# Final LayerNorm rows: centring and gamma on Vector, scaling by the inverse deviation on Scalar, software-pipelined by one row

A Trainium2 kernel in raw Bass, reviewed for correctness before it was run.

## The reference

~~~python
import jax, jax.numpy as jnp
from jax import lax
import numpy as np
D_MODEL = 1024
BATCH = 1
SEQ = 1024
DEPTH = 1
HEAD_DIM = 64
N_Q_HEADS = D_MODEL // HEAD_DIM
N_KV_HEADS = N_Q_HEADS // 4
GQA_GROUP = N_Q_HEADS // N_KV_HEADS
ATTN_WIDTH = N_Q_HEADS * HEAD_DIM
KV_WIDTH = N_KV_HEADS * HEAD_DIM
WINDOW = 128
BLOCK = 128
CONV_WIDTH = D_MODEL
CONV_K = 3
D_FF = -(-8 * D_MODEL // (3 * 256)) * 256
SPLIT_SIZES = (ATTN_WIDTH, KV_WIDTH, KV_WIDTH, CONV_WIDTH, CONV_WIDTH, CONV_WIDTH, D_MODEL, D_MODEL)
IN_WIDTH = sum(SPLIT_SIZES)
SPLIT_POINTS = np.cumsum(SPLIT_SIZES)[:-1].tolist()
ALPHA = (2.0 * DEPTH) ** 0.25
BETA = (8.0 * DEPTH) ** -0.25
LN_EPS = 1e-5
NEG_INF = -1e30
kernel_name = "hybrid_shortconv_swa_sink_alibi_deepnorm"
def layer_norm(x, g, b):
    xf = x.astype(jnp.float32)
    mu = jnp.mean(xf, axis=-1, keepdims=True)
    var = jnp.mean(jnp.square(xf - mu), axis=-1, keepdims=True)
    y = (xf - mu) * lax.rsqrt(var + LN_EPS) * g.astype(jnp.float32) + b.astype(jnp.float32)
    return y.astype(x.dtype)
def alibi_slopes(n_heads):
    return np.array([2.0 ** (-8.0 * (i + 1) / n_heads) for i in range(n_heads)], dtype=np.float32)
def short_conv_mixer(b_gate, c_gate, h, conv_w):
    u = c_gate * h
    rhs = conv_w[:, None, :].astype(u.dtype)
    y = lax.conv_general_dilated(u, rhs, window_strides=(1,), padding=[(CONV_K - 1, 0)],
                                 dimension_numbers=('NWC', 'WIO', 'NWC'),
                                 feature_group_count=CONV_WIDTH)
    return b_gate * y
def sliding_window_attention(q, k, v, sinks):
    bsz, seq = q.shape[0], q.shape[1]
    nblk = seq // BLOCK
    qb = q.reshape(bsz, nblk, BLOCK, N_KV_HEADS, GQA_GROUP, HEAD_DIM)
    def band(t):
        tb = t.reshape(bsz, nblk, BLOCK, N_KV_HEADS, HEAD_DIM)
        prev = jnp.pad(tb[:, :-1], ((0, 0), (1, 0), (0, 0), (0, 0), (0, 0)))
        return jnp.concatenate([prev, tb], axis=2)
    kb, vb = band(k), band(v)
    scores = jnp.einsum('bnqkgd,bnskd->bnkgqs', qb, kb).astype(jnp.float32) * (HEAD_DIM ** -0.5)
    qi = np.arange(BLOCK)[:, None]
    kj = np.arange(2 * BLOCK)[None, :]
    dist = BLOCK + qi - kj
    in_window = (dist >= 0) & (dist < WINDOW)
    key_pos = (np.arange(nblk)[:, None] - 1) * BLOCK + np.arange(2 * BLOCK)[None, :]
    valid = in_window[None] & (key_pos >= 0)[:, None, :]
    slopes = alibi_slopes(N_Q_HEADS).reshape(N_KV_HEADS, GQA_GROUP)
    bias = -slopes[:, :, None, None] * np.abs(dist).astype(np.float32)[None, None]
    scores = jnp.where(valid[None, :, None, None], scores + bias, NEG_INF)
    sink = sinks.astype(jnp.float32).reshape(N_KV_HEADS, GQA_GROUP)[:, :, None, None]
    m = jnp.maximum(jnp.max(scores, axis=-1, keepdims=True), sink)
    p = jnp.exp(scores - m)
    probs = p / (jnp.sum(p, axis=-1, keepdims=True) + jnp.exp(sink - m))
    out = jnp.einsum('bnkgqs,bnskd->bnqkgd', probs.astype(v.dtype), vb)
    return out.reshape(bsz, seq, ATTN_WIDTH)
def setup_inputs(seed: int = 0) -> dict:
    key = jax.random.key(seed)
    ks = jax.random.split(key, 13)
    f32 = jnp.float32
    x = jax.random.normal(ks[0], (BATCH, SEQ, D_MODEL), f32)
    w_in = jax.random.normal(ks[1], (DEPTH, D_MODEL, IN_WIDTH), f32) * D_MODEL ** -0.5
    conv_w = jax.random.normal(ks[2], (DEPTH, CONV_K, CONV_WIDTH), f32) * CONV_K ** -0.5
    attn_sinks = jax.random.normal(ks[3], (DEPTH, N_Q_HEADS), f32) * 0.5
    w_out = jax.random.normal(ks[4], (DEPTH, D_MODEL, D_MODEL), f32) * (D_MODEL ** -0.5 * BETA)
    ln1_g = 1.0 + 0.02 * jax.random.normal(ks[5], (DEPTH, D_MODEL), f32)
    ln1_b = 0.02 * jax.random.normal(ks[6], (DEPTH, D_MODEL), f32)
    w_gate = jax.random.normal(ks[7], (DEPTH, D_MODEL, D_FF), f32) * D_MODEL ** -0.5
    w_up = jax.random.normal(ks[8], (DEPTH, D_MODEL, D_FF), f32) * D_MODEL ** -0.5
    w_down = jax.random.normal(ks[9], (DEPTH, D_FF, D_MODEL), f32) * (D_FF ** -0.5 * BETA)
    ln2_g = 1.0 + 0.02 * jax.random.normal(ks[10], (DEPTH, D_MODEL), f32)
    ln2_b = 0.02 * jax.random.normal(ks[11], (DEPTH, D_MODEL), f32)
    return {"x": x, "w_in": w_in, "conv_w": conv_w, "attn_sinks": attn_sinks, "w_out": w_out,
            "ln1_g": ln1_g, "ln1_b": ln1_b, "w_gate": w_gate, "w_up": w_up, "w_down": w_down,
            "ln2_g": ln2_g, "ln2_b": ln2_b}
def reference(x, w_in, conv_w, attn_sinks, w_out, ln1_g, ln1_b, w_gate, w_up, w_down, ln2_g, ln2_b):
    bsz, seq = x.shape[0], x.shape[1]
    for l in range(DEPTH):
        proj = jnp.einsum('bsd,de->bse', x, w_in[l])
        q, k, v, cb, cc, ch, g_conv, g_attn = jnp.split(proj, SPLIT_POINTS, axis=-1)
        y_conv = short_conv_mixer(cb, cc, ch, conv_w[l])
        y_attn = sliding_window_attention(q, k, v, attn_sinks[l])
        merged = jax.nn.sigmoid(g_conv) * y_conv + jax.nn.sigmoid(g_attn) * y_attn
        mix = jnp.einsum('bse,ed->bsd', merged, w_out[l])
        x = layer_norm(ALPHA * x + mix, ln1_g[l], ln1_b[l])
        hid = jax.nn.silu(jnp.einsum('bsd,df->bsf', x, w_gate[l])) * jnp.einsum('bsd,df->bsf', x, w_up[l])
        ffn = jnp.einsum('bsf,fd->bsd', hid, w_down[l])
        x = layer_norm(ALPHA * x + ffn, ln2_g[l], ln2_b[l])
    return x.reshape(bsz, seq, D_MODEL)
_drawn_inputs = setup_inputs
def setup_inputs(seed=0):
    import zlib
    import numpy as np
    out = dict(_drawn_inputs(seed))
    spreads = {}
    factors = {'attn_sinks': 7.906, 'ln2_g': 2.923, 'ln2_b': 2.83}
    for name, (base, spread) in spreads.items():
        noise = np.random.default_rng([zlib.crc32(name.encode()), seed]).standard_normal(out[name].shape)
        drawn = base * np.exp(spread * noise) if base else spread * noise
        out[name] = __import__('jax').numpy.asarray(drawn.astype(out[name].dtype))
    for name, factor in factors.items():
        out[name] = (out[name] * factor).astype(out[name].dtype)
    return out
~~~

## The kernel before

This version passed the check below.

Parts that the change does not touch are left out, as marked.

~~~python
from contextlib import ExitStack
import numpy as np
import concourse.bass as bass
from concourse import mybir
F32 = mybir.dt.float32
F32R = mybir.dt.float32r
ALU = mybir.AluOpType
ACT = mybir.ActivationFunctionType
AX_X = mybir.AxisListType.X
P = 128
D = 1024
S = 1024
DT = D // P
HALF = 512
HD = 64
NQ, NKV = 16, 4
G = NQ // NKV
NB = S // P
DFF = 2816
FT = DFF // P
NG = FT // 2
ALPHA = 2.0 ** 0.25
EPS = 1e-5
NEG = -1e30
SCALE = HD ** -0.5
COL_Q, COL_K, COL_V = 0, D, D + NKV * HD
COL_CB = COL_V + NKV * HD
COL_CC, COL_CH, COL_GC, COL_GA = (COL_CB + D * n for n in (1, 2, 3, 4))
PRO_TILES = 4
TILES = [("q", 0), ("q", 1), ("ga", 0), ("ga", 1)] + [(x, j) for j in (0, 1) for x in ("cc", "ch", "gc", "cb")]
PRO_UNITS = [(0, 0), (1, 0), (0, 1), (1, 1), (2, 0), (2, 1), (3, 0), (3, 1)]
NT = len(TILES)
IN_TILES = PRO_TILES + NKV * NT
OUT_TILES = 2 * DT
COLS = {"q": COL_Q, "ga": COL_GA, "cc": COL_CC, "ch": COL_CH, "cb": COL_CB, "gc": COL_GC}
# ... lines 36 to 48 left out
STEPS = head_schedule()
WARM = [26, 4, 4, 4, 0]
LAST = [("unit", 0), ("rows", 0), ("unit", 1), ("silu", 0), ("rows", 1), ("unit", 2), ("rows", 2), ("unit", 3),
        ("silu", 1)] + [("rows", i) for i in range(3, NB)]
SOFT = 8
def turned(n, kb):
    return 0 if n == 0 else 2 * n - 1 + kb
NTURN = 2 * NB - 1
def build(nc, x, w_in, conv_w, sinks, w_out, ln1_g, ln1_b, w_gate, w_up, w_down, ln2_g, ln2_b, out):
    ctx = ExitStack()
    with ctx:
        def sem(name):
            return ctx.enter_context(nc.semaphore(name))
        def sb(stack, name, shape, dt=F32):
            return stack.enter_context(nc.sbuf_tensor(name, shape, dt))
# ... lines 64 to 136 left out
        ps = ctx.enter_context(nc.psum_tensor("ps", [P, 8, HALF], F32))
        SCORE, TURN, OUT = 3, 5, 7
# ... lines 139 to 143 left out
        x_turned, x_hi_s, x_lo_s = sem("x_turned"), sem("x_hi_done"), sem("x_lo_done")
        w_hi_s, w_lo_s = sem("w_hi_done"), sem("w_lo_done")
        unit_s = sem("unit_done")
        k_copied, v_copied, v_turned, v_kept = sem("k_copied"), sem("v_copied"), sem("v_turned"), sem("v_kept")
        prep_act, prep_dve = sem("head_prep_act"), sem("head_prep_dve")
        q_hi_s, q_lo_s = sem("q_hi_done"), sem("q_lo_done")
        ga_s, cc_s, gc_s = sem("ga_tanh_done"), sem("cc_copied"), sem("gc_tanh_done")
        conv_s = sem("conv_step")
        scores_s, soft_s, exp_s = sem("scores_done"), sem("softmax_step"), sem("exp_done")
        turn_s, pt_hi_s, pt_lo_s = sem("probs_turned"), sem("pt_hi_done"), sem("pt_lo_done")
        values_s, olo_s, o_s = sem("values_done"), sem("o_lo_copied"), sem("o_step")
        merge_s = sem("merge_done")
        m_hi_s, m_lo_s, xsum_s = sem("m_hi_done"), sem("m_lo_done"), sem("x_sum_done")
        out_s, res_s = sem("out_unit_done"), sem("res_tile_done")
        acc_s, cen_s, sq_s = sem("channel_sum_step"), sem("centred"), sem("squared")
        even_s, odd_s, stat_s = sem("even_squares_step"), sem("odd_squares_step"), sem("stat_done")
        std_s, inv_s, norm_s = sem("std_done"), sem("inverse_done"), sem("normalised")
        n_hi_s, n_lo_s, scaled_s = sem("norm_hi_done"), sem("norm_lo_done"), sem("residual_scaled")
        fw_in = [sem(f"ffn_w_landed{i}") for i in range(6)]
        fw_hi_s, fw_lo_s = sem("ffn_w_hi_done"), sem("ffn_w_lo_done")
        f_s, d_s = sem("gate_up_unit_done"), sem("down_unit_done")
        silu_s, hid_s, add_s = sem("silu_act_step"), sem("hidden_step"), sem("down_added")
        rows_in = sem("ln2_rows_in")
        ot_s, bn_s, std2_s, inv2_s = sem("rows_turned"), sem("row_stats_step"), sem("row_std_done"), sem("row_inverse_done")
        rcen_s, rgam_s, rout_s = sem("rows_centred"), sem("rows_scaled"), sem("rows_done")
        last_s = sem("last_half_row_done")
        stored = [sem(f"stored{i}") for i in range(4)]
        block = ctx.enter_context(nc.Block())
        def half(h):
            return slice(h * HALF, (h + 1) * HALF)
        def blk(n):
            return slice(n * P, (n + 1) * P)
        def fp(ap):
            return ap.bitcast(F32)
        def unit_bank(u):
            return u % 3
        def consumed(k, u):
            kind, j = TILES[u // 2]
            h = u % 2
            if kind == "q":
                return q_lo_s, 8 * k + 4 * j + 2 * h + 2
            if kind == "ga":
                return ga_s, 4 * k + 2 * j + h + 1
            if kind == "cc":
                return cc_s, 4 * k + 2 * j + h + 1
            if kind == "gc":
                return gc_s, 4 * k + 2 * j + h + 1
            return conv_s, 24 * k + 12 * j + (4 * h + 1 if kind == "ch" else 11 + h)
        def ffn_raw(s):
# ... lines 193 to 207 left out
        OB = 4
        MEAN, VAR, INV = 6, 7, 5
        ROW_BANKS = [4, 6, 4, 6, 0, 2, 4, 6]
        def row_out(i):
            return raw_b[:, i % 4].rearrange("p t c -> p (t c)") if i % 4 < 2 else raw_d[:, i % 4 - 2]
        def row_banks(i):
            return ps[:, ROW_BANKS[i]:ROW_BANKS[i] + 2, :]
        @block.sync
# ... lines 216 to 273 left out
        def _(pool):
# ... lines 275 to 297 left out
            def merge(k, h):
                pool.wait_ge(conv_s, k * 24 + (23 + h))
                pool.wait_ge(o_s, k * (3 * NB) + (3 * NB // 2) * (h + 1))
                both = res[:, bass.ds(k * 2, 2), half(h)]
                pool.tensor_tensor(both, both, tga[:, :, half(h)], ALU.add).then_inc(merge_s, 1)
            with pool.Fori(0, NKV) as k:
                for i in range(NT):
# ... lines 305 to 311 left out
            def channel_sum(q, m):
# ... lines 313 to 319 left out
                else:
                    pool.wait_ge(acc_s, 7 * q + m - 1)
                pool.tensor_tensor(acc[:], first, res[:, m, half(q)], ALU.add).then_inc(acc_s, 1)
            def even_squares(q):
                for m in (2, 4, 6):
                    pool.wait_ge(sq_s, 8 * q + m + 1)
                    if m > 2:
                        pool.wait_ge(even_s, 3 * q + m // 2 - 1)
                    pool.tensor_tensor(sq_acc[:, 0], sq_acc[:, 0], sq[:, 0], ALU.add).then_inc(even_s, 1)
            def out_low_part(v):
                pool.wait_ge(w_hi_s, IN_TILES + v + 1)
# ... lines 331 to 335 left out
                out_low_part(v)
            even_squares(0)
            for v in (12, 13):
                out_low_part(v)
            ffn_low_part(0, 0)
            for v in range(3):
                channel_sum(1, v)
            out_low_part(14)
            channel_sum(1, 3)
            out_low_part(15)
            channel_sum(1, 4)
            ffn_low_part(0, 1)
            channel_sum(1, 5)
            ffn_low_part(0, 2)
            channel_sum(1, 6)
            channel_sum(1, 7)
            ffn_low_part(0, 3)
            even_squares(1)
            ffn_low_part(0, 4)
            ffn_low_part(0, 5)
            with pool.Fori(1, NG) as g:
                for s in range(6):
                    ffn_low_part(g, s)
            pool.wait_ge(rows_in, 32)
            for i in range(NB):
                cols = slice(0, HALF if i == NB - 1 else D)
                pool.wait_ge(rgam_s, i + 1)
                pool.tensor_tensor(row_out(i)[:, cols], row_out(i)[:, cols], ln2_rows[:, 1, cols],
                                   ALU.add).then_inc(rout_s, 1)
        @block.scalar
        def _(act):
            def high_part(landed, slot, free, count):
                act.wait_ge(w_in_s[slot], landed)
                if free is not None:
                    act.wait_ge(free, count)
                act.activation(w_hi[:, slot], raw[:, slot], ACT.Copy).then_inc(w_hi_s, 1)
            def x_high(i):
                act.wait_ge(x_turned, i + 1)
                st, cg = i // 2, i % 2
                act.activation(act_hi[:, 4 * cg:4 * cg + 4, blk(st)],
                               ps[:, 4 + i % 4, :].rearrange("p (c s) -> p c s", c=4), ACT.Copy).then_inc(x_hi_s, 1)
            for i in range(16):
                x_high(i)
                if i == 1:
                    high_part(16, 0, None, 0)
                if i == 7:
                    high_part(16, 1, None, 0)
            for n, (t, h) in enumerate(PRO_UNITS):
                act.wait_ge(unit_s, n + 1)
                bank = ps[:, unit_bank(n + 1), :]
                if t < 2:
                    if n >= 2:
                        act.wait_ge(v_turned, n - 1)
                    act.activation(yc[:, half(n % 2)], bank, ACT.Copy).then_inc(v_copied, 1)
                else:
                    j = t - 2
                    for e in range(2):
                        for to in range(2):
                            act.activation(res[to * HD:(to + 1) * HD, 2 * (2 * j + e), half(h)],
                                           bank[e * HD:(e + 1) * HD, :], ACT.Copy).then_inc(k_copied, 1)
                if (t, h) in ((0, 1), (1, 1), (2, 1)):
                    high_part(16 * ((t + 2) // 2 + 1), t % 2, unit_s, n + 1)
            act.wait_ge(v_kept, 8)
            act.wait_ge(k_copied, 16)
            with act.Fori(0, NKV) as k:
                high_part(k * (16 * NT // 2) + 16 * ((PRO_TILES + 1) // 2 + 1), 1, unit_s,
                          k * (2 * NT) + 2 * PRO_TILES)
                act.activation(ks_hi[:], res[:, bass.ds(k * 2, 1), :].rearrange("p a s -> p (a s)"), ACT.Copy).then_inc(prep_act, 1)
                act.activation(vs[:, :, 0:HD],
                               res[:, bass.ds(k * 2 + 1, 1), 0:NB * HD].rearrange("p a (b d) -> p (a b) d", b=NB),
                               ACT.Copy).then_inc(prep_act, 1)
                for step, n in STEPS:
                    if step == "unit":
# ... lines 409 to 412 left out
                        if kind in ("q", "ga", "cc", "gc"):
                            act.wait_ge(unit_s, done)
                        if kind == "q":
                            for e in range(2):
                                rows = slice(e * HD, (e + 1) * HD)
                                act.activation(q_st[rows, 2 * j + e, half(h)], bank[rows, :],
                                               ACT.Copy).then_inc(q_hi_s, 1)
                        elif kind == "ga":
                            act.activation(tga[:, j, half(h)], bank, ACT.Tanh, scale=0.5).then_inc(ga_s, 1)
                        elif kind == "cc":
                            if j:
                                act.wait_ge(conv_s, k * 24 + 12)
                            act.activation(ccs[:, half(h)], bank, ACT.Copy).then_inc(cc_s, 1)
                        elif kind == "gc":
                            if j:
                                act.wait_ge(conv_s, k * 24 + 10)
                            act.activation(tgc[:, half(h)], bank, ACT.Tanh, scale=0.5).then_inc(gc_s, 1)
                        if h == 1 and n < 2 * NT - 1:
                            i = n // 2
# ... lines 432 to 439 left out
                    elif step == "turn":
                        for kb in range(1 if n == 0 else 0, 2):
                            i = k * NTURN + (turned(n, kb) + 1)
                            act.wait_ge(turn_s, i)
                            act.activation(pt_hi[:, kb], ps[:, TURN + kb, :], ACT.Copy).then_inc(pt_hi_s, 1)
                    else:
                        act.wait_ge(values_s, k * NB + (n + 1))
                        if n:
                            act.wait_ge(o_s, k * (3 * NB) + 3 * n)
                        act.activation(o_lo[:], ps[HD:P, OUT, :], ACT.Copy).then_inc(olo_s, 1)
                act.wait_ge(merge_s, k * 2 + 1)
            def mixer_high(h, m):
                act.activation(m_hi[h][:, m], res[:, m, half(h)], ACT.Copy, scale=0.5).then_inc(m_hi_s, 1)
            act.wait_ge(merge_s, 2 * NKV - 1)
            for m in range(DT):
# ... lines 455 to 459 left out
            def ffn_high_part(g, s, free, count):
                act.wait_ge(fw_in[s], (g + 1) * 16)
                act.wait_ge(free, count)
                act.activation(ffn_hi(s), ffn_raw(s), ACT.Copy).then_inc(fw_hi_s, 1)
            def squares(q, ms=range(DT)):
                for m in ms:
# ... lines 466 to 470 left out
            def root(q):
                act.wait_ge(stat_s, 3 * q + 2)
                act.activation(std[:], ps[:, VAR, 0:4], ACT.Sqrt, bias=eps[:]).then_inc(std_s, 1)
            def norm_high(q, ms):
                for m in ms:
                    act.wait_ge(norm_s, 8 * q + m + 1)
                    act.activation(act_hi[:, m, half(q)], res[:, m, half(q)], ACT.Identity,
                                   bias=lnb[:, m:m + 1]).then_inc(n_hi_s, 1)
            def out_high_part(v):
                act.wait_ge(w_in_s[v % 2], 16 * ((IN_TILES + v) // 2 + 1))
                act.wait_ge(out_s, out_slot_free(v))
                act.activation(out_hi(v), raw[:, v % 2], ACT.Copy).then_inc(w_hi_s, 1)
            act.wait_ge(params_in, 16 * 6)
            out_high_part(2)
# ... lines 485 to 501 left out
            def silu(g, h, t):
                act.wait_ge(f_s, g * 8 + (4 * h + 2 * t + 1))
                if h:
                    act.wait_ge(hid_s, g * 12 + (3 * t + 1))
                act.activation(tanh_g[:, t], ps[:, 2 * t, :], ACT.Tanh, scale=0.5).then_inc(silu_s, 1)
                act.wait_ge(hid_s, g * 12 + (6 * h + 3 * t + 2))
                act.activation(hid_hi[:, t, half(h)], hid[:, t], ACT.Copy, scale=0.5).then_inc(silu_s, 1)
            squares(1)
            silu(0, 0, 0)
            root(1)
            norm_high(1, range(DT))
            silu(0, 0, 1)
            ffn_high_part(0, 4, out_s, OUT_TILES)
            ffn_high_part(0, 5, out_s, OUT_TILES)
            with act.Fori(0, NG - 1) as g:
                silu(g, 1, 0)
                silu(g, 1, 1)
                for s in range(4):
                    ffn_high_part(g + 1, s, f_s, g * 8 + 8)
                for s in (4, 5):
                    ffn_high_part(g + 1, s, d_s, g * 16 + 16)
                act.wait_ge(hid_s, g * 12 + 12)
                silu(g + 1, 0, 0)
                silu(g + 1, 0, 1)
            def row_centre(i):
                act.wait_ge(bn_s, 4 * i + 3)
                act.activation(std2[:, i % 2:i % 2 + 1], mv[:, i % 2, 1:2], ACT.Sqrt, bias=eps[:]).then_inc(std2_s, 1)
                act.wait_ge(bn_s, 4 * i + 4)
                if i >= 4:
                    act.wait_ge(stored[i % 4], 16 * (i // 4))
                for bs in ((0, 2),) if i < NB - 1 else ((0, 1), (1, 2)):
                    cols = slice(bs[0] * HALF, bs[1] * HALF)
                    act.activation(row_out(i)[:, cols].rearrange("p (b s) -> p b s", s=HALF),
                                   row_banks(i)[:, bs[0]:bs[1]], ACT.Identity,
                                   bias=neg_mean[:, i % 2:i % 2 + 1]).then_inc(rcen_s, 1)
            for step, n in LAST:
                if step == "silu":
                    silu(NG - 1, 1, n)
                elif step == "rows":
                    row_centre(n)
        @block.vector
        def _(dve):
            dve.wait_ge(tables, 13)
            for i in range(16):
                dve.wait_ge(x_hi_s, i + 1)
                st, cg = i // 2, i % 2
                dst = (slice(None), slice(4 * cg, 4 * cg + 4), blk(st))
                dve.tensor_tensor(act_lo[dst], ps[:, 4 + i % 4, :].rearrange("p (c s) -> p c s", c=4),
                                  fp(act_hi[dst]), ALU.subtract).then_inc(x_lo_s, 1)
            for i in range(4):
                j, h = PRO_UNITS[i]
                dve.wait_ge(v_turned, i + 1)
                src = ps[:, 3 + i % 2, :].rearrange("p (b e d) -> p e b d", b=4, e=2)
                for e in range(2):
                    dst = res[:, 2 * (2 * j + e) + 1, 4 * HD * h:4 * HD * (h + 1)].rearrange("p (b d) -> p b d", b=4)
                    dve.tensor_copy(dst, src[:, e]).then_inc(v_kept, 1)
            dve.wait_ge(params_in, 16 * 6)
            with dve.Fori(0, NKV) as k:
                def prep_done(n):
                    dve.wait_ge(prep_dve, k * 9 + n)
                dve.wait_ge(prep_act, k * 2 + 1)
                dve.tensor_tensor(ks_lo[:], res[:, bass.ds(k * 2, 1), :].rearrange("p a s -> p (a s)"),
                                  fp(ks_hi[:]), ALU.subtract).then_inc(prep_dve, 1)
                dve.wait_ge(prep_act, k * 2 + 2)
# ... lines 566 to 568 left out
                for g in range(G):
                    dve.scalar_tensor_tensor(out=bias[:, g], in0=negdist[:], scalar=slope[:, g:g + 1], in1=mask[:],
                                             op0=ALU.mult, op1=ALU.add).then_inc(prep_dve, 1)
                prep_done(6)
                dve.tensor_scalar(slope[:], slope[:], 2.0 ** (-8.0 * G / NQ), None, ALU.mult).then_inc(prep_dve, 1)
                dve.tensor_copy(snkc[:], snk[:, bass.ds(k * G, G)]).then_inc(prep_dve, 1)
                dve.tensor_copy(cwc[:], cw[:, bass.ds(k * 2, 2), :]).then_inc(prep_dve, 1)
# ... lines 576 to 579 left out
                def unit(n):
# ... lines 581 to 585 left out
                    if kind == "q":
                        for e in range(2):
                            rows, other = slice(e * HD, (e + 1) * HD), slice((1 - e) * HD, (2 - e) * HD)
                            dve.wait_ge(q_hi_s, k * 8 + (4 * j + 2 * h + 2))
                            dve.tensor_tensor(q_st[other, 2 * j + e, cols], bank[rows, :],
                                              fp(q_st[rows, 2 * j + e, cols]), ALU.subtract).then_inc(q_lo_s, 1)
                    elif kind == "ch":
                        dve.wait_ge(unit_s, done)
                        dve.wait_ge(cc_s, k * 4 + (2 * j + h + 1))
                        conv_done(j, 4 * h)
                        dve.tensor_tensor(u_pad[:, 2 + h * HALF:2 + (h + 1) * HALF], bank, ccs[:, cols],
                                          ALU.mult).then_inc(conv_s, 1)
                        conv_done(j, 4 * h + 1)
                        dve.tensor_scalar(yc[:, cols], u_pad[:, h * HALF:(h + 1) * HALF], cwc[:, j, 0:1], None,
                                          ALU.mult).then_inc(conv_s, 1)
                        for t in (1, 2):
                            conv_done(j, 4 * h + 1 + t)
                            dve.scalar_tensor_tensor(out=yc[:, cols], in0=u_pad[:, h * HALF + t:(h + 1) * HALF + t],
                                                     scalar=cwc[:, j, t:t + 1], in1=yc[:, cols], op0=ALU.mult,
                                                     op1=ALU.add).then_inc(conv_s, 1)
                    elif kind == "gc":
                        dve.wait_ge(gc_s, k * 4 + (2 * j + h + 1))
                        conv_done(j, 8 + h)
                        dve.scalar_tensor_tensor(out=yc[:, cols], in0=tgc[:, cols], scalar=1.0, in1=yc[:, cols],
                                                 op0=ALU.add, op1=ALU.mult).then_inc(conv_s, 1)
                    elif kind == "cb":
                        dve.wait_ge(unit_s, done)
                        conv_done(j, 10 + h)
                        dve.tensor_tensor(res[:, bass.ds(k * 2 + j, 1), cols].rearrange("p a s -> p (a s)"), bank,
                                          yc[:, cols], ALU.mult).then_inc(conv_s, 1)
                def soft_done(n, step):
                    if SOFT * n + step:
                        dve.wait_ge(soft_s, k * (SOFT * NB) + (SOFT * n + step))
                def softmax(n):
# ... lines 620 to 622 left out
                    dve.scalar_tensor_tensor(out=prob[:, :, lo:], in0=scores_ps[:, :, lo:], scalar=SCALE,
                                             in1=bias[:, :, lo:], op0=ALU.mult, op1=ALU.add).then_inc(soft_s, 1)
                    soft_done(n, 1)
                    dve.tensor_reduce(mx[:], prob[:, :, lo:], AX_X, ALU.max).then_inc(soft_s, 1)
                    soft_done(n, 2)
                    dve.tensor_tensor(mx[:], mx[:], snkc[:], ALU.max).then_inc(soft_s, 1)
                    soft_done(n, 3)
                    dve.tensor_scalar(neg_m[:], mx[:], -1.0, None, ALU.mult).then_inc(soft_s, 1)
# ... lines 631 to 693 left out
            def invert(q):
                dve.wait_ge(std_s, q + 1)
                dve.reciprocal(inv[:], std[:]).then_inc(inv_s, 1)
            def norm_low(q, m):
                dve.wait_ge(n_hi_s, 8 * q + m + 1)
# ... lines 699 to 701 left out
            def normalise_half(q, ms):
                dve.wait_ge(stat_s, 3 * q + 3)
                dve.wait_ge(sq_s, 8 * q + 8)
                for m in ms:
                    tile = res[:, m, half(q)]
                    dve.scalar_tensor_tensor(out=tile, in0=tile, scalar=lng[:, m:m + 1], in1=ps[:, INV, :],
                                             op0=ALU.mult, op1=ALU.mult).then_inc(norm_s, 1)
                    if m > ms[0]:
                        norm_low(q, m - 1)
                norm_low(q, ms[-1])
            def scale_residual(q):
                dve.wait_ge(n_lo_s, 8 * q + 8)
                for m in range(DT):
                    dve.tensor_scalar(res[:, m, half(q)], res[:, m, half(q)], lnb[:, m:m + 1], ALPHA,
                                      ALU.add, ALU.mult).then_inc(scaled_s, 1)
            dve.memset(inv[:], 0.0).then_inc(res_s, OB)
            for m in range(DT):
                mixer_low(0, m)
            for v in range(OUT_TILES):
# ... lines 721 to 725 left out
                dve.scalar_tensor_tensor(out=res[:, m, half(h)], in0=res[:, m, half(h)], scalar=ALPHA,
                                         in1=ps[:, v % OB, :], op0=ALU.mult, op1=ALU.add).then_inc(res_s, 1)
                if h == 0:
                    mixer_low(1, m)
# ... lines 730 to 739 left out
            def hidden(g, h, t):
# ... lines 741 to 743 left out
                dve.scalar_tensor_tensor(out=hid[:, t], in0=tanh_g[:, t], scalar=1.0, in1=ps[:, 2 * t, :],
                                         op0=ALU.add, op1=ALU.mult).then_inc(hid_s, 1)
                dve.wait_ge(f_s, g * 8 + (4 * h + 2 * t + 2))
                dve.wait_ge(hid_s, g * 12 + (6 * h + 3 * t + 1))
                dve.tensor_tensor(hid[:, t], hid[:, t], ps[:, 2 * t + 1, :], ALU.mult).then_inc(hid_s, 1)
                dve.wait_ge(silu_s, g * 8 + (4 * h + 2 * t + 2))
                dve.scalar_tensor_tensor(out=hid_lo[:, t, half(h)], in0=hid[:, t], scalar=0.5,
                                         in1=fp(hid_hi[:, t, half(h)]), op0=ALU.mult,
                                         op1=ALU.subtract).then_inc(hid_s, 1)
            dve.wait_ge(res_s, OB + OUT_TILES)
            centre(1)
            hidden(0, 0, 0)
            invert(1)
            normalise_half(1, range(DT))
            hidden(0, 0, 1)
            scale_residual(1)
            dve.wait_ge(scaled_s, 2 * DT)
            def add_down(g, v):
                h, m = v // DT, v % DT
                dve.wait_ge(d_s, g * 16 + (v + 1))
                dve.tensor_tensor(res[:, m, half(h)], res[:, m, half(h)], ps[:, 4 + v % 4, :],
                                  ALU.add).then_inc(add_s, 1)
            with dve.Fori(0, NG - 1) as g:
                hidden(g, 1, 0)
                hidden(g, 1, 1)
                for v in range(2 * DT):
                    add_down(g, v)
                dve.wait_ge(add_s, g * 16 + 16)
                dve.wait_ge(hid_s, g * 12 + 12)
                hidden(g + 1, 0, 0)
                hidden(g + 1, 0, 1)
            def row_stats(i):
                k = i % 2
                for b in range(2):
                    dve.wait_ge(ot_s, 2 * i + b + 1)
                    dve.bn_stats(bn[:, k, b], row_banks(i)[:, b]).then_inc(bn_s, 1)
                dve.wait_ge(bn_s, 4 * i + 2)
                dve.bn_aggr(mv[:, k], bn[:, k].rearrange("p b s -> p (b s)")).then_inc(bn_s, 1)
                dve.wait_ge(bn_s, 4 * i + 3)
                dve.tensor_scalar(neg_mean[:, k:k + 1], mv[:, k, 0:1], -1.0, None, ALU.mult).then_inc(bn_s, 1)
            def row_scale(i):
                k = i % 2
                dve.wait_ge(std2_s, i + 1)
                dve.reciprocal(inv2[:, k:k + 1], std2[:, k:k + 1]).then_inc(inv2_s, 1)
                dve.wait_ge(inv2_s, i + 1)
                for b in range(1 if i < NB - 1 else 2):
                    cols = slice(0, D) if i < NB - 1 else half(b)
                    dve.wait_ge(rcen_s, i + b + 1)
                    dve.scalar_tensor_tensor(out=row_out(i)[:, cols], in0=row_out(i)[:, cols],
                                             scalar=inv2[:, k:k + 1], in1=ln2_rows[:, 0, cols], op0=ALU.mult,
                                             op1=ALU.mult).then_inc(rgam_s, 1)
            dve.wait_ge(rows_in, 32)
            for step, n in LAST:
                if step == "silu":
                    hidden(NG - 1, 1, n)
                elif step == "rows":
                    row_stats(n)
                    row_scale(n)
            last = row_out(NB - 1)[:, half(1)]
            dve.wait_ge(rgam_s, NB + 1)
            dve.tensor_tensor(last, last, ln2_rows[:, 1, half(1)], ALU.add).then_inc(last_s, 1)
        @block.tensor
        def _(pe):
            def product(bank, w_h, w_l, a_hi, a_lo, tiles, ready=None):
                for t in range(tiles):
                    if ready is not None:
                        ready(t)
                    pe.matmul(bank, w_h(t), a_hi(t), start=(t == 0), stop=False)
                    pe.matmul(bank, w_h(t), a_lo(t), start=False, stop=False)
                    last = pe.matmul(bank, w_l(t), a_hi(t), start=False, stop=(t == tiles - 1))
                return last
            def project(slot, h, bank, ready=None):
                return product(ps[:, bank, :], lambda t: w_hi[:, slot, t], lambda t: w_lo[:, slot, t],
                               lambda t: act_hi[:, t, half(h)], lambda t: act_lo[:, t, half(h)], DT, ready)
            pe.wait_ge(tables, 2)
            def warm_up(n):
                for _ in range(n):
                    pe.transpose(ps[:, 3, 0:P], ident[:], ident[:])
            def turn_x(i):
                st, cg = i // 2, i % 2
                pe.wait_ge(x_in[st], 16)
                if i >= 4:
                    pe.wait_ge(x_lo_s, i - 3)
                for c in range(4):
                    last = pe.transpose(ps[:, 4 + i % 4, blk(c)], xs[:, st, blk(4 * cg + c)], ident[:])
                last.then_inc(x_turned, 1)
            def turn_v(i):
                pe.wait_ge(v_copied, i + 1)
                if i >= 2:
                    pe.wait_ge(v_kept, 2 * (i - 1))
                for b in range(4):
                    last = pe.transpose(ps[:, 3 + i % 2, blk(b)], yc[:, (i % 2) * HALF + b * P:(i % 2) * HALF + (b + 1) * P],
                                        ident[:])
                last.then_inc(v_turned, 1)
            def weave(at, ready=None):
                def hook(t):
# ... lines 840 to 867 left out
            with pe.Fori(0, NKV) as k:
                for step, n in STEPS:
# ... lines 870 to 891 left out
                    elif step == "turn":
# ... lines 893 to 895 left out
                        for kb in range(1 if n == 0 else 0, 2):
                            for g in range(G):
                                last = pe.transpose(ps[:, TURN + kb, blk(g)], prob[:, g, blk(kb)], ident[:])
                            last.then_inc(turn_s, 1)
                    else:
                        pe.wait_ge(pt_lo_s, k * NTURN + (turned(n, 1) + 1))
# ... lines 902 to 904 left out
                        for kb in kbs:
                            for part in (pt_hi, pt_lo):
                                last = pe.matmul(ps[:, OUT, :], vs[:, n - 1 + kb, :], part[:, kb],
                                                 start=(kb == kbs[0] and part is pt_hi),
                                                 stop=(kb == 1 and part is pt_lo))
                        last.then_inc(values_s, 1)
                pe.wait_ge(gc_s, k * 4 + 4)
                pe.wait_ge(conv_s, k * 24 + 23)
# ... lines 913 to 916 left out
            def variance(q):
                pe.wait_ge(even_s, 3 * (q + 1))
                pe.wait_ge(odd_s, 3 * (q + 1))
                for b in range(4):
                    for part in range(2):
                        last = pe.matmul(ps[:, VAR, b:b + 1], sq_acc[:, part, blk(b)], mean_of[:, 0:1],
                                         start=(part == 0), stop=(part == 1))
                last.then_inc(stat_s, 1)
            def spread(q):
                pe.wait_ge(inv_s, q + 1)
                for b in range(4):
                    last = pe.matmul(ps[:, INV, blk(b)], inv[:, b:b + 1].broadcast_to([P, P]), ident[:],
                                     start=True, stop=True)
                last.then_inc(stat_s, 1)
            def project_out(h, v, w, bank, at={}):
                pe.wait_ge(w_lo_s, v + (IN_TILES + 1))
# ... lines 933 to 958 left out
            head_hooks = {0: {5: lambda: mean(1)}, 2: {1: lambda: variance(1), 6: lambda: spread(1)}}
            for s in range(4):
                pe.wait_ge(res_s, OUT_TILES + s + 1)
                gate_up(0, 0, s, weave(head_hooks.get(s, {}),
                                       (lambda t: pe.wait_ge(n_lo_s, t + 1)) if s == 0 else None))
            def second_half(g, s):
                pe.wait_ge(hid_s, g * 12 + (3 * (s // 2) + 1 + s % 2))
                gate_up(g, 1, s, (lambda t: pe.wait_ge(n_lo_s, DT + t + 1)) if s == 0 else None)
            with pe.Fori(0, NG - 1) as g:
                for s in range(4):
                    second_half(g, s)
                for h in range(2):
                    for m in range(DT):
                        down(g, h, m)
                for s in range(4):
                    pe.wait_ge(hid_s, g * 12 + (6 + 3 * (s // 2) + 1 + s % 2))
                    gate_up(g + 1, 0, s)
                pe.wait_ge(add_s, g * 16 + 2 * DT)
            def last_rows(i):
                g = NG - 1
                pe.wait_ge(hid_s, g * 12 + 6 * (i // 4 + 1))
                if i == 0:
                    pe.wait_ge(fw_lo_s, g * 6 + 6)
                if ROW_BANKS[i] in ROW_BANKS[:i]:
                    pe.wait_ge(rcen_s, max(j for j in range(i) if ROW_BANKS[j] == ROW_BANKS[i]) + 1)
                for b in range(2):
                    bank = row_banks(i)[:, b]
                    for c in range(4):
                        pe.matmul(bank[:, blk(c)], res[:, 4 * b + c, blk(i)], ident[:], is_transpose=True,
                                  start=(c == 0), stop=False)
                    for t in range(2):
                        pe.matmul(bank, hid_hi[:, t, blk(i)], wd_hi[:, t, half(b)], start=False, stop=False)
                        pe.matmul(bank, hid_hi[:, t, blk(i)], wd_lo[:, t, half(b)], start=False, stop=False)
                        last = pe.matmul(bank, hid_lo[:, t, blk(i)], wd_hi[:, t, half(b)], start=False, stop=(t == 1))
                    last.then_inc(ot_s, 1)
            for step, n in LAST:
                if step == "unit":
                    second_half(NG - 1, n)
                elif step == "rows":
                    last_rows(n)
_INS = ["x", "w_in", "conv_w", "attn_sinks", "w_out", "ln1_g", "ln1_b", "w_gate", "w_up", "w_down", "ln2_g", "ln2_b"]
def kernel(**inputs):
    import concourse.bacc as bacc
    from concourse.bass_utils import run_bass_kernel_spmd
    nc = bacc.Bacc("TRN2", target_bir_lowering=False, num_devices=1)
    arrays, args = {}, []
    for name in _INS:
        a = np.ascontiguousarray(inputs[name])
        arrays[f"in_{name}"] = a
        args.append(nc.dram_tensor(f"in_{name}", a.shape, mybir.dt.from_np(a.dtype), kind="ExternalInput").ap())
    out = nc.dram_tensor("out", (1, S, D), F32, kind="ExternalOutput").ap()
# ... lines 1010 to 1013 left out
~~~

## The change

The change rebalances the closing row-wise LayerNorm. Vector now reads PSUM once per row to form `(x - mean) * gamma`. Scalar multiplies by the inverse standard deviation, and GpSimd adds beta for rows 0 to 6. Each row's inverse and centring run between the two `bn_stats` of the next row, so Vector does not wait for the square root. Vector finishes the last row in two half-row instructions that fuse the scale and the beta, so that its first half can be stored early.

~~~diff
--- before.py
+++ after.py
@@ -164,9 +164,9 @@
         f_s, d_s = sem("gate_up_unit_done"), sem("down_unit_done")
         silu_s, hid_s, add_s = sem("silu_act_step"), sem("hidden_step"), sem("down_added")
         rows_in = sem("ln2_rows_in")
         ot_s, bn_s, std2_s, inv2_s = sem("rows_turned"), sem("row_stats_step"), sem("row_std_done"), sem("row_inverse_done")
-        rcen_s, rgam_s, rout_s = sem("rows_centred"), sem("rows_scaled"), sem("rows_done")
+        rgam_s, rscl_s, rout_s = sem("rows_centred"), sem("rows_scaled"), sem("rows_done")
         last_s = sem("last_half_row_done")
         stored = [sem(f"stored{i}") for i in range(4)]
         block = ctx.enter_context(nc.Block())
         def half(h):
@@ -356,13 +356,11 @@
             with pool.Fori(1, NG) as g:
                 for s in range(6):
                     ffn_low_part(g, s)
             pool.wait_ge(rows_in, 32)
-            for i in range(NB):
-                cols = slice(0, HALF if i == NB - 1 else D)
-                pool.wait_ge(rgam_s, i + 1)
-                pool.tensor_tensor(row_out(i)[:, cols], row_out(i)[:, cols], ln2_rows[:, 1, cols],
-                                   ALU.add).then_inc(rout_s, 1)
+            for i in range(NB - 1):
+                pool.wait_ge(rscl_s, i + 1)
+                pool.tensor_tensor(row_out(i), row_out(i), ln2_rows[:, 1, :], ALU.add).then_inc(rout_s, 1)
         @block.scalar
         def _(act):
             def high_part(landed, slot, free, count):
                 act.wait_ge(w_in_s[slot], landed)
@@ -522,24 +520,26 @@
                     ffn_high_part(g + 1, s, d_s, g * 16 + 16)
                 act.wait_ge(hid_s, g * 12 + 12)
                 silu(g + 1, 0, 0)
                 silu(g + 1, 0, 1)
-            def row_centre(i):
+            def row_root(i):
                 act.wait_ge(bn_s, 4 * i + 3)
+                if i >= 2:
+                    act.wait_ge(inv2_s, i - 1)
                 act.activation(std2[:, i % 2:i % 2 + 1], mv[:, i % 2, 1:2], ACT.Sqrt, bias=eps[:]).then_inc(std2_s, 1)
-                act.wait_ge(bn_s, 4 * i + 4)
-                if i >= 4:
-                    act.wait_ge(stored[i % 4], 16 * (i // 4))
-                for bs in ((0, 2),) if i < NB - 1 else ((0, 1), (1, 2)):
-                    cols = slice(bs[0] * HALF, bs[1] * HALF)
-                    act.activation(row_out(i)[:, cols].rearrange("p (b s) -> p b s", s=HALF),
-                                   row_banks(i)[:, bs[0]:bs[1]], ACT.Identity,
-                                   bias=neg_mean[:, i % 2:i % 2 + 1]).then_inc(rcen_s, 1)
+            def row_scale(i):
+                act.wait_ge(inv2_s, i + 1)
+                act.wait_ge(rgam_s, i + 1)
+                act.activation(row_out(i), row_out(i), ACT.Copy, scale=inv2[:, i % 2:i % 2 + 1]).then_inc(rscl_s, 1)
+            def row_act(i):
+                if i:
+                    row_scale(i - 1)
+                row_root(i)
             for step, n in LAST:
                 if step == "silu":
                     silu(NG - 1, 1, n)
                 elif step == "rows":
-                    row_centre(n)
+                    row_act(n)
         @block.vector
         def _(dve):
             dve.wait_ge(tables, 13)
             for i in range(16):
@@ -771,38 +771,56 @@
                 dve.wait_ge(add_s, g * 16 + 16)
                 dve.wait_ge(hid_s, g * 12 + 12)
                 hidden(g + 1, 0, 0)
                 hidden(g + 1, 0, 1)
-            def row_stats(i):
+            def row_stats(i, b):
+                dve.wait_ge(ot_s, 2 * i + b + 1)
+                dve.bn_stats(bn[:, i % 2, b], row_banks(i)[:, b]).then_inc(bn_s, 1)
+            def row_mean(i):
                 k = i % 2
-                for b in range(2):
-                    dve.wait_ge(ot_s, 2 * i + b + 1)
-                    dve.bn_stats(bn[:, k, b], row_banks(i)[:, b]).then_inc(bn_s, 1)
                 dve.wait_ge(bn_s, 4 * i + 2)
+                if i >= 2:
+                    dve.wait_ge(std2_s, i - 1)
                 dve.bn_aggr(mv[:, k], bn[:, k].rearrange("p b s -> p (b s)")).then_inc(bn_s, 1)
                 dve.wait_ge(bn_s, 4 * i + 3)
                 dve.tensor_scalar(neg_mean[:, k:k + 1], mv[:, k, 0:1], -1.0, None, ALU.mult).then_inc(bn_s, 1)
-            def row_scale(i):
+            def row_centre(i):
                 k = i % 2
-                dve.wait_ge(std2_s, i + 1)
-                dve.reciprocal(inv2[:, k:k + 1], std2[:, k:k + 1]).then_inc(inv2_s, 1)
-                dve.wait_ge(inv2_s, i + 1)
+                dve.wait_ge(bn_s, 4 * i + 4)
+                if i >= 4:
+                    dve.wait_ge(stored[i % 4], 16 * (i // 4))
                 for b in range(1 if i < NB - 1 else 2):
                     cols = slice(0, D) if i < NB - 1 else half(b)
-                    dve.wait_ge(rcen_s, i + b + 1)
-                    dve.scalar_tensor_tensor(out=row_out(i)[:, cols], in0=row_out(i)[:, cols],
-                                             scalar=inv2[:, k:k + 1], in1=ln2_rows[:, 0, cols], op0=ALU.mult,
-                                             op1=ALU.mult).then_inc(rgam_s, 1)
+                    banks = row_banks(i).rearrange("p b s -> p (b s)")
+                    dve.scalar_tensor_tensor(out=row_out(i)[:, cols], in0=banks[:, cols], scalar=neg_mean[:, k:k + 1],
+                                             in1=ln2_rows[:, 0, cols], op0=ALU.add, op1=ALU.mult).then_inc(rgam_s, 1)
+            def row_inverse(i):
+                dve.wait_ge(std2_s, i + 1)
+                if i >= 2:
+                    dve.wait_ge(rscl_s, i - 1)
+                dve.reciprocal(inv2[:, i % 2:i % 2 + 1], std2[:, i % 2:i % 2 + 1]).then_inc(inv2_s, 1)
+            def rows(i):
+                row_stats(i, 0)
+                if i:
+                    row_inverse(i - 1)
+                    row_centre(i - 1)
+                row_stats(i, 1)
+                row_mean(i)
             dve.wait_ge(rows_in, 32)
             for step, n in LAST:
                 if step == "silu":
                     hidden(NG - 1, 1, n)
                 elif step == "rows":
-                    row_stats(n)
-                    row_scale(n)
-            last = row_out(NB - 1)[:, half(1)]
-            dve.wait_ge(rgam_s, NB + 1)
-            dve.tensor_tensor(last, last, ln2_rows[:, 1, half(1)], ALU.add).then_inc(last_s, 1)
+                    rows(n)
+            n = NB - 1
+            row_centre(n)
+            row_inverse(n)
+            dve.wait_ge(inv2_s, NB)
+            for b, done in enumerate((rout_s, last_s)):
+                cols = half(b)
+                dve.wait_ge(rgam_s, NB + b)
+                dve.scalar_tensor_tensor(out=row_out(n)[:, cols], in0=row_out(n)[:, cols], scalar=inv2[:, n % 2:n % 2 + 1],
+                                         in1=ln2_rows[:, 1, cols], op0=ALU.mult, op1=ALU.add).then_inc(done, 1)
         @block.tensor
         def _(pe):
             def product(bank, w_h, w_l, a_hi, a_lo, tiles, ready=None):
                 for t in range(tiles):
@@ -979,9 +997,9 @@
                 pe.wait_ge(hid_s, g * 12 + 6 * (i // 4 + 1))
                 if i == 0:
                     pe.wait_ge(fw_lo_s, g * 6 + 6)
                 if ROW_BANKS[i] in ROW_BANKS[:i]:
-                    pe.wait_ge(rcen_s, max(j for j in range(i) if ROW_BANKS[j] == ROW_BANKS[i]) + 1)
+                    pe.wait_ge(rgam_s, max(j for j in range(i) if ROW_BANKS[j] == ROW_BANKS[i]) + 1)
                 for b in range(2):
                     bank = row_banks(i)[:, b]
                     for c in range(4):
                         pe.matmul(bank[:, blk(c)], res[:, 4 * b + c, blk(i)], ident[:], is_transpose=True,
~~~

## The check

The check is the build for the chip, then a run in the instruction-level simulator with its race detector on. The run must end, and the outputs must be finite and agree with the reference within bounds. The ways it can end:

A. it passes
B. a data race: two accesses to the same memory (SBUF, PSUM or DRAM) that nothing orders, a PSUM bank conflict among them
C. a semaphore race: a wait that different increments can meet, or an increment or clear that is not ordered with a wait and can change what the wait sees
D. deadlock or hang: instructions wait on each other for ever, whether the build finds the cycle, the simulator stops, or the run times out
E. NaN or inf turns up in an output or on the way
F. wrong values: finite, but they differ from the reference by more than the check allows
G. a read of memory that was never written or still holds another tile's data, or an access out of bounds
H. the build refuses the kernel: no space, an operand or instruction that the hardware rules do not allow, or a check of the builder such as low-precision accumulation
I. the chip stops the program with an error

## The review, before the run

**PSUM banks.** PE refills a row's banks after `pe.wait_ge(rgam_s, max(...) + 1)`. Rows 0 to 6 give one `rgam_s` increment each, so row 2 waits for 1, row 3 for 2, row 6 for 3 and row 7 for 4. `row_centre(j)` is the last reader of those banks, and it waits for `bn_s` past both `bn_stats`. Rows 4 and 5 use banks 0 to 3 behind the unchanged `hid_s` wait. Safe.

**`bn_s`.** The order per row is still stats, stats, aggr, negate, all on Vector. The interleaved inverse and centre of row i-1 add nothing to it, so 4i+2, 4i+3 and 4i+4 still hold.

**Two-slot buffers.**
- `mv`: `row_mean(i)` waits `std2_s >= i-1`, the root of row i-2. Safe.
- `std2`: `row_root(i)` waits `inv2_s >= i-1`, the reciprocal of row i-2. Safe.
- `inv2`: `row_inverse(i)` waits `rscl_s >= i-1`, the scale of row i-2. For row 7 this is 6. Safe.
- `neg_mean`: reader and next writer are both on Vector, with waits on later Vector completions between them. The old code reused `inv2` the same way. Safe.

**`row_out`.** Vector is now the first writer. Rows 0 to 3 overlay FFN staging, and PE's `fw_lo_s` wait before row 0 reaches Vector through `ot_s`. Rows 4 to 7 wait on `stored[i % 4]`. The chain `rgam_s`, `rscl_s`, `rout_s` orders Vector, Scalar, GpSimd and the store for rows 0 to 6.

**Deadlock.** Vector `rows(i)` needs root i-1, which follows scale i-2, which needs Vector work from `rows(i-1)`. PE row 2 needs centre 0, which is in `rows(1)`. The silu and unit steps fit this order. No cycle.

**Operands and numerics.** The centring has one PSUM input and a `[P,1]` scalar, and the two banks flatten contiguously. The Trainium skill's ScalarE page allows a per-partition scale operand. The algebra is unchanged.

**Least trusted: `rout_s`.** It used to be incremented by GpSimd alone, eight times. GpSimd now does `range(NB - 1)`, seven increments. The eighth comes from Vector, through `for b, done in enumerate((rout_s, last_s))`.

The total is still 8, so nothing hangs. The store code is not shown and not in the diff, so it presumably still waits `rout_s >= i + 1` for row i. Row 6 then needs 7, which should mean seven GpSimd additions.

No wait orders Vector's increment after GpSimd's row 6. Before its first final instruction Vector waits for `std2_s >= 8`, `rscl_s >= 6`, `inv2_s >= 8` and `rgam_s >= 8`. Through Scalar's program order this proves that scale 6 is done. It does not prove that GpSimd has added beta to row 6. The only link back to GpSimd is `stored[3] >= 16`, the store of row 3.

So `rout_s` can reach 7 as six GpSimd increments plus Vector's, and row 6 would be stored while GpSimd is still writing it.

The timing is close. After centre 6, Scalar needs about 1.1 µs for scale 6. GpSimd's 1024-element add then takes about 2.2 µs by the Trainium skill's GPSIMD page, ending near 3.4 µs. Vector in that time does stats, mean, two half-row centres, a reciprocal and one half-row, ending near 3.2 µs. Either order is plausible, and an order-based detector needs no unlucky timing.

Elsewhere the kernel splits such counters by engine (`prep_act` and `prep_dve`, `even_s` and `odd_s`), and the old tail had `last_s` for Vector. Vector's first half of row 7 needs its own semaphore, or a wait for `rout_s >= 7` before it.

The semaphore fault should be reported before, or instead of, the data race on `row_out(6)` that it causes.

A 9%, B 8%, C 78%, D 1%, E 0.5%, F 1.5%, G 0.5%, H 1%, I 0.5%.

Forecast: C

## The result

The version failed with a semaphore race.

~~~text
SemaphoreRace: DVE (I-2435) increments semaphore 177:rows_done from 7 to 8 and is not ordered after SP (I-278)'s wait for it >= 5, which can be met by Pool (I-552) (incremented it to 5) and also by this update: on hardware the wait may pass after either.
~~~

## The repair

A later version passed the same check. Against the failing version:

~~~diff
--- before.py
+++ after.py
@@ -259,20 +259,20 @@
                     sp.wait_ge(fw_lo_s, g * 6 + (s - 5))
                     load_ffn(g, s)
             sp.wait_ge(scaled_s, 2 * DT)
             for n, row in enumerate((ln2_g, ln2_b)):
                 sp.dma_start(ln2_rows[:, n, :], row[0:1, :].partition_broadcast(P)).then_inc(rows_in, 16)
             for i in range(NB - 1):
                 sp.wait_ge(rout_s, i + 1)
                 sp.dma_start(out[0, blk(i), :], row_out(i)).then_inc(stored[i % 4], 16)
             i = NB - 1
-            for b, half_done in enumerate((rout_s, last_s)):
-                sp.wait_ge(half_done, NB if b == 0 else 1)
+            for b in range(2):
+                sp.wait_ge(last_s, b + 1)
                 sp.dma_start(out[0, blk(i), half(b)], row_out(i)[:, half(b)]).then_inc(stored[i % 4], 16)
             for i in range(4):
                 sp.wait_ge(stored[i], 16 * (NB // 4 + (i == 3)))
         @block.gpsimd
         def _(pool):
             pool.memset(ident[:], 0.0).then_inc(tables, 1)
             pool.wait_ge(tables, 1)
             pool.affine_select(out=ident[:], in_=ident[:], compare_op=ALU.not_equal, fill=1.0, base=0,
                                pattern=[[-1, P]], channel_multiplier=1).then_inc(tables, 1)
@@ -809,23 +809,23 @@
             for step, n in LAST:
                 if step == "silu":
                     hidden(NG - 1, 1, n)
                 elif step == "rows":
                     rows(n)
             n = NB - 1
             row_centre(n)
             row_inverse(n)
             dve.wait_ge(inv2_s, NB)
-            for b, done in enumerate((rout_s, last_s)):
+            for b in range(2):
                 cols = half(b)
                 dve.wait_ge(rgam_s, NB + b)
                 dve.scalar_tensor_tensor(out=row_out(n)[:, cols], in0=row_out(n)[:, cols], scalar=inv2[:, n % 2:n % 2 + 1],
-                                         in1=ln2_rows[:, 1, cols], op0=ALU.mult, op1=ALU.add).then_inc(done, 1)
+                                         in1=ln2_rows[:, 1, cols], op0=ALU.mult, op1=ALU.add).then_inc(last_s, 1)
         @block.tensor
         def _(pe):
             def product(bank, w_h, w_l, a_hi, a_lo, tiles, ready=None):
                 for t in range(tiles):
                     if ready is not None:
                         ready(t)
                     pe.matmul(bank, w_h(t), a_hi(t), start=(t == 0), stop=False)
                     pe.matmul(bank, w_h(t), a_lo(t), start=False, stop=False)
                     last = pe.matmul(bank, w_l(t), a_hi(t), start=False, stop=(t == tiles - 1))
~~~

## Which parts matter

Each of these was run through the same check:

- only the part of the repair at lines 268 to 269 (from `for b, half_done in enumerate((rout_s, last_s)):`) of the failing version: failed with a semaphore race, as before
- only the part of the repair at lines 822 to 822 (from `in1=ln2_rows[:, 1, cols], op0=ALU.mult, op1=ALU.add).then_inc(done, 1)`) of the failing version: deadlocked ("DeadlockException: Deadlock detected! / simulate(): machine quiescent with 5 timeline(s) still parked — deadlock: /   core 0 I-284: parked on SemWait { wait: SyncWait { sync_type: semaphore, id: 177, ant_name: Some("rows_done"), wait_mode: sem_ge_imm, wait_value: Some(8), wait_reg: None }, receive_overhead_ns: 0 }")
- the repair without its part at lines 268 to 269 (from `for b, half_done in enumerate((rout_s, last_s)):`) of the failing version: deadlocked ("DeadlockException: Deadlock detected! / simulate(): machine quiescent with 5 timeline(s) still parked — deadlock: /   core 0 I-284: parked on SemWait { wait: SyncWait { sync_type: semaphore, id: 177, ant_name: Some("rows_done"), wait_mode: sem_ge_imm, wait_value: Some(8), wait_reg: None }, receive_overhead_ns: 0 }")
- the repair without its part at lines 818 to 818 (from `for b, done in enumerate((rout_s, last_s)):`) of the failing version: passed the check

## Why

**The cause.** Two engines now increment `rout_s`, and the store loop on SP reads its value as a count of finished rows: `sp.wait_ge(rout_s, i + 1)`. Before the change GpSimd made all eight increments in program order, so a value of n meant that rows 0 to n-1 had their beta (of row 7, only its first half).

After the change GpSimd makes seven, in `for i in range(NB - 1):`. Vector makes the eighth, through `for b, done in enumerate((rout_s, last_s)):`. The total is still 8, so SP's last wait on it can still be met. A middle value no longer says which engine supplied it.

**Why the tool names the wait for 5.** Before Vector's extra increment, the only thing tying Vector to SP's store loop is the `row_out` reuse wait in `row_centre`, `dve.wait_ge(stored[i % 4], 16 * (i // 4))`.
- For i = 4, 5, 6 and 7 it asks for 16 on `stored[0]` to `stored[3]`, the stores of rows 0 to 3.
- SP issues the store of row 3 after its wait for `rout_s >= 4`, so waits 1 to 4 precede Vector's increment.
- The wait for row 4, `rout_s >= 5`, is the first that nothing places before it.

Vector's other waits in the row steps, on `ot_s`, `bn_s`, `std2_s`, `rscl_s`, `inv2_s` and `rgam_s`, lead to Scalar, PE or Vector itself. None adds a dependence on a GpSimd beta addition to row 4, 5 or 6. The order therefore allows GpSimd to stand at 4 while Vector raises the semaphore to 5. SP would then store row 4 before its beta is added. The waits for 6 and 7 are open in the same way.

In the reported run Vector's increment took the value from 7 to 8, so there GpSimd had already finished row 6. The race was reported on missing order, not on a wrong outcome.

**What repairs it.** Two parts are needed together:
- `.then_inc(last_s, 1)` on both of Vector's final halves leaves `rout_s` to GpSimd alone.
- `sp.wait_ge(last_s, b + 1)` makes SP wait on `last_s` for both halves of row 7.

The runs of parts decide this. The SP part alone still shows the race, because Vector still increments `rout_s`. The Vector part alone deadlocks: `rout_s` ends at 7 while SP's wait for the first half of row 7 still asks for 8. The repair without the SP part deadlocks in the same way. Without the loop-header edit at line 818 the repair passes, so that edit is tidying.

This is a cure. `rout_s` and `last_s` each have one incrementing engine in program order, so each count again names finished rows or halves. The other parts of the change passed with it unaltered.

**Not settled.** No run shows a wrong row in the output. Whether the detector would also have reported a data race on `row_out` is not known. Keeping both engines on `rout_s` and adding a Vector wait for `rout_s >= 7` was not run.

## On a chip

By the code it could do harm: if Vector's increment came before GpSimd's addition to row 4, 5 or 6, SP could store that row without its beta, or partly added, giving finite wrong values. The Trainium skill's architecture overview says engines run in parallel and synchronise only through semaphores, so nothing else would hold the order. No chip run is shown, and in the simulated run GpSimd had finished first.

## The review in hindsight

The review forecast C and found the cause. The deciding step was following `rout_s` from one incrementing engine to two while its total stayed at 8, then listing Vector's waits before its increment: "The only link back to GpSimd is `stored[3] >= 16`, the store of row 3."

It drew less from that fact than it holds. It worked out only the case "six GpSimd increments plus Vector's" and row 6. The same link leaves the wait for 5 open first, with four GpSimd increments plus Vector's, and that is the wait the tool named. Its timing estimate put Vector slightly ahead, whereas in the run GpSimd finished first; the review rightly did not rest on that.

Of its two suggested fixes, a semaphore apart from `rout_s` is what the repair does, by reusing `last_s` for both halves. The extra wait for `rout_s >= 7` was not run.

## What to carry to other kernels

When work moves from one engine to another, list for each semaphore which engines increment it. A preserved total lets a wait for the full count be met but does not keep the middle values meaningful. If a consumer waits for successive values as a count of finished items, keep the increments on one engine's own compute instructions (DMA completions are not ordered by their issuing engine), or find the wait that orders the second engine's increment against each of those values. When splitting off a semaphore, move the increment and its wait together: here one alone left the race and the other alone deadlocked.
